# Gated stick-breaking and sliding-window attention block with projections and final norm

A Trainium2 kernel in Tile, and a series of changes to it. Each change is traced through the code, then its result is given.

The kernel handles 2048 tokens as four groups of 512, in two halves of two groups each. In each half it scales and projects the input, runs sliding-window attention (`window`) and stick-breaking attention (`stick`) woven with projection matmuls, and then computes gate tiles in pairs by a seven-product block scheme (`seven`) on high and low float32r parts. PE runs in code order throughout, while Activation, DVE, GpSimd and the DMA queue follow scheduler order except inside `manual_schedule` blocks that list them. Weights, temporaries and accumulators come from tagged pools with few slots, such as `wh` and `wl` with three, `tmp` with seven, `xs` with four and the PSUM tags with one or two. A tile takes its slot at its first write and gives it back after its last reader, so slot counts and the order of the code together decide what can proceed.

## The inputs

The reference program's inputs, by name, type and shape:

~~~text
x: float32 [1, 2048, 1024]
meta_tokens: float32 [16, 1024]
norm_gain: float32 [1, 1024]
w_in: float32 [1, 1024, 6400]
w_branch_sb: float32 [1, 512, 1024]
w_branch_swa: float32 [1, 1024, 1024]
w_out: float32 [1, 1024, 1024]
attn_sinks: float32 [1, 16]
final_norm_gain: float32 [1024]
~~~

## The kernel

This version passes the check below. Parts that the changes do not touch are left out, as marked.

~~~python
from contextlib import ExitStack
import concourse.bass as bass
import concourse.tile as tile
from concourse import mybir
from concourse._compat import with_exitstack
F32 = mybir.dt.float32
F32R = mybir.dt.float32r
I32 = mybir.dt.int32
BF16 = mybir.dt.bfloat16
AF = mybir.ActivationFunctionType
ALU = mybir.AluOpType
AX = mybir.AxisListType
PSUM = bass.MemoryType.PSUM
DRAM = bass.MemoryType.DRAM
P = 128
D = 1024
KT = D // P
SEQ = 2048
NM = 16
GT = 512
RW = GT + NM
NB = SEQ // P
EPS = 1e-6
LT = 5
REST = ((11, 14), (16, 18))
PLAIN = 18
XS = 4
QB = 4
MID = 3
XP = (3, 7)
HS = True
SR = (1.05, 1.09)
ULAG = 3
AB = 6
QW = 6.0
C_SBQ, C_SBK, C_SBV, C_SWQ, C_SWK, C_SWV, C_SBZ, C_SWZ, C_GSB, C_GSW = (
    0, 512, 1024, 1536, 2560, 2688, 2816, 3328, 4352, 5376)
def f32(ap):
    return ap.bitcast(F32)
@with_exitstack
def tile_kernel(ctx, tc, x, xt, meta, metat, gain, w_in, w_sb, w_sw, w_out, sinks, fgain,
                cost, sint, ident_c, sel_c, out):
    nc = tc.nc
    V, A, G, T = nc.vector, nc.scalar, nc.gpsimd, nc.tensor
    def DMA(dst, src):
        nc.sync.dma_start(*(t.bitcast(F32) if t.dtype == F32R else t for t in (dst, src)))
    ctx.enter_context(tc.manual_schedule(engines={mybir.EngineType.PE}))
    cp = ctx.enter_context(tc.tile_pool(name="const", bufs=1, side="left"))
    dp = ctx.enter_context(tc.tile_pool(name="dram", bufs=1, space=DRAM))
    pp = ctx.enter_context(tc.tile_pool(name="ps", bufs=1, space=PSUM))
    def ps(tag):
        return pp.tile([P, 512], F32, tag=tag, name="ps_" + tag, bufs={"g": 2, "z": 2, "zm": 1, "t": 2, "o": 1}[tag])
    A.preload_act_table_set("natural_log_exp_and_others")
    ident = cp.tile([P, P], F32, name="ident")
    gn = cp.tile([P, KT], F32, name="gn")
    sel = cp.tile([P, 2, P], I32, name="sel")
    skb = cp.tile([P, 16], F32, name="skb")
    def late_consts():
        for i in range(2):
            DMA(sel[:, i, :], sel_c)
        DMA(skb, sinks.to_broadcast([P, 16]))
    vm = cp.tile([P, 4, P], F32R, name="vm")
    wm = [cp.tile([P, GT], F32R, name=f"wm{i}") for i in range(2)]
    vn = cp.tile([P, 4], F32, name="vn")
    vf = cp.tile([P, 16], F32, name="vf")
    mx = cp.tile([P, KT, 48], F32R, name="mx")
    mcs = cp.tile([P, 40], F32, name="mcs")
    for t in (vm, mx):
        V.memset(f32(t), 0.0)
    def dram(name, shape, dt=F32):
        return dp.tile(shape, dt, tag=name, name=name)
# ... lines 72 to 83 left out
    vsplit, hsplit = [False], [True]
    def split(h, l, src):
        if hsplit[0]:
            A.copy(h, src)
        else:
            G.tensor_scalar(h, src, 1.0, 1.0, op0=ALU.mult, op1=ALU.mult)
        (V if vsplit[0] else G).tensor_tensor(l, src, f32(h), op=ALU.subtract)
    def evac_split(h, l, acc, scale=1.0):
        A.activation(h, acc, AF.Copy, scale=scale)
        V.scalar_tensor_tensor(l, acc, scale, f32(h), op0=ALU.mult, op1=ALU.subtract)
    def rsqrt(r, ssq, pool, mid=lambda: None, t=None):
# ... lines 95 to 98 left out
        if t is None:
            t = pool.tile([P, 4], F32, tag="nwt", name="nwt", bufs=2)[:r.shape[0], :r.shape[1]]
# ... lines 101 to 119 left out
    def chain(*gens):
        for g in gens:
            yield from g
    def drain(*gens):
        for _ in chain(*gens):
            pass
    wp = ctx.enter_context(tc.tile_pool(name="w", bufs=1, side="right"))
    kept = {}
    put_off, ready = [], {}
    def load(c0, w=w_in):
        raw = wp.tile([P, KT, P], F32, tag="raw", name="raw", bufs=2)[:, :w.shape[2], :]
        DMA(raw, w[c0 // P])
        return raw
    def weights(c0, w=w_in, raw=None, split=split):
# ... lines 134 to 136 left out
        wh, wl = (wp.tile([P, KT, P], F32R, tag=t, name=t, bufs=3)[:, :n, :] for t in ("wh", "wl"))
# ... lines 138 to 152 left out
    def rings():
        lp = cst.enter_context(tc.tile_pool(name="cl", bufs=1, side="left"))
        return lambda dt=F32R: lp.tile([P, GT], dt, tag="L", name="ringl", bufs=32)
    def gated(src, zz, keys, ring, stg):
        out, rest = {}, None
        for k, g in keys:
# ... lines 159 to 172 left out
    def finish(ringl, osw, first):
        cp = cst.enter_context(tc.tile_pool(name="wb", bufs=1, side="right"))
        banks = iter(range(1 << 30))
        def bank():
            return ps("gzt"[next(banks) % 3])
        def ringr(n, dt=F32R):
            return cp.tile([P, GT], dt, tag=f"R{n}", name="ringr", bufs=16)
        def small(tag, bufs):
            return cp.tile([P, GT], F32, tag=tag, name=tag, bufs=bufs)
        fg = cp.tile([P, D], F32, name="fg")
        DMA(fg, fgain.to_broadcast([P, D]))
        small("gt", 3), ringr(0), ringr(1)
        cp.tile([P, 48], F32, name="padr")
# ... lines 186 to 192 left out
        for half, groups in enumerate(halves):
# ... lines 194 to 228 left out
            for g in groups:
                for ts_ in ((0, 1, 2), (3,)) if g == groups[0] else ((0, 1), (2, 3)):
                    res, ssq = {}, {}
                    end = (half, g, ts_[-1]) == (1, groups[1], 3)
                    for ch in range(2):
                        cs = slice(ch * GT, (ch + 1) * GT)
                        for t in ts_:
                            row = g * GT + t * P
                            if ch == 0:
                                res[t] = cp.tile([P, D], F32, tag="xr", name="res", bufs=3)
# ... lines 239 to 248 left out
                            sq = cp.tile([P, GT], mybir.dt.bfloat16, tag="a", name="sq", bufs=AB)
                            if ch == 0:
                                ssq[t] = cp.tile([P, 2], F32, tag="ssq", name="ssq2", bufs=4)
# ... lines 252 to 255 left out
                            if end and t == 3:
                                V.tensor_tensor(r, r, fg[:, cs], op=ALU.mult)
                                if ch == 0:
                                    s0 = cp.tile([P, 1], F32, tag="rs", name="rs2", bufs=4)
                                    V.tensor_scalar(s0, ssq[t][:, 0:1], 1.0 / D, EPS, op0=ALU.mult, op1=ALU.add)
                    for t in ts_:
                        row = g * GT + t * P
                        if end and t == 3:
                            s1 = ssq[t][:, 1:2]
                            rs, u = (cp.tile([P, 1], F32, tag="rs", name="rs2", bufs=4) for _ in range(2))
# ... lines 266 to 278 left out
                        rs = cp.tile([P, 1], F32, tag="rs", name="rs2", bufs=4)
# ... lines 280 to 289 left out
    xp = fst.enter_context(tc.tile_pool(name="x", bufs=1, side="right"))
    tp = fst.enter_context(tc.tile_pool(name="tmp", bufs=1, side="right"))
    xh, xl = {}, {}
    def tmp(dt=F32, rows=P):
        return tp.tile([rows, GT], dt, tag="tmp", name="tmp", bufs=7)
    def ring_x(dt=F32):
        return tp.tile([P, GT], dt, tag="xs", name="xs", bufs=XS)
    def sums():
        return tp.tile([P, 2, 4], F32, tag="ssq", name="ssq", bufs=3)
    def squares(src, rows, n):
        ssq = sums()
        for i in range(n):
# ... lines 302 to 306 left out
    def scales(ssq, rows, n, tag="rs", mid=lambda: None):
        V.tensor_tensor(ssq[:rows, 0, :n], ssq[:rows, 0, :n], ssq[:rows, 1, :n], op=ALU.add)
        rs = tp.tile([P, 4], F32, tag=tag, name="rs", bufs=2)
        rsqrt(rs[:rows, :n], ssq[:rows, 0, :n], tp, mid)
        return rs
    def spread(rs, rows, n):
        acc = ps("t")
        for i in range(n):
            T.transpose(acc[:, i * rows:(i + 1) * rows], rs[:rows, i:i + 1].to_broadcast([rows, P]), ident[:rows, :rows])
        return acc[:, :n * rows]
    def scale_rows(rs, rb=None):
        if rb is None:
            rb = tp.tile([P, GT], F32, tag="rb", name="rb", bufs=1)
        A.copy(rb, spread(rs, P, 4))
        return rb
    def x_tiles(key, n):
        xh[key] = xp.tile([P, KT, GT], F32R, tag=f"xh{n}", name="xh")
        xl[key] = xp.tile([P, KT, GT], F32R, tag=f"xl{n}", name="xl")
    def normal(g, k, t, rb):
        V.scalar_tensor_tensor(t, t, gn[:, k:k + 1], rb, op0=ALU.mult, op1=ALU.mult)
        A.copy(xh[g][:, k, :], t)
        yield
        V.tensor_tensor(xl[g][:, k, :], t, f32(xh[g][:, k, :]), op=ALU.subtract)
# ... lines 330 to 356 left out
    def gemm_meta(pm, w):
        for k in range(KT):
            for t in w:
                T.matmul(pm[:48, :P], lhsT=mx[:, k, :], rhs=t[:, k, :], start=k == 0 and t is w[0],
                         stop=k == KT - 1 and t is w[1])
    def meta_sum(pm):
        t = tp.tile([NM, P], F32, tag="ms", name="ms", bufs=2)
        A.copy(t, pm[32:48, :P])
        V.tensor_tensor(t, pm[0:NM, :P], t, op=ALU.add)
        return t
    def meta_cols(ms, bank="zm"):
        tr = ps(bank)
        T.transpose(tr[:, :NM], ms, ident[:NM, :NM])
        return tr[:, :NM]
    def col_tile(w, g, use, first=False, bank="g", mbank="zm"):
        acc = ps(bank)
        pm = ps(mbank) if first else None
        yield from gemm(acc, w, g, pm)
        use(g, acc, None if pm is None else meta_sum(pm))
        yield 0.65
    spare = [False]
    held_ms = {}
    def load_held():
        for p in range(2):
            held_ms[p] = tp.tile([NM, P], F32, tag="msh", name="msh", bufs=2)
            DMA(held_ms[p], msd[p])
        pending.extend(held)
    def low(acc):
        return acc.bitcast(F32R) if spare[0] else tmp(F32R)
    def sb_k(p):
        def use(g, acc, ms):
            h, l = tmp(F32R), low(acc)
            evac_split(h, l, acc)
            for i, t in enumerate((h, l)):
                DMA(kd[p][g][i][:, :GT], t)
            if ms is not None:
                def later():
                    mc = meta_cols(held_ms[p] if p < 2 else ms, "t" if p < 2 else "zm")
                    h, l = tmp(F32R)[:, :NM], tmp(F32R)[:, :NM]
                    A.copy(h, mc)
                    V.tensor_tensor(l, mc, f32(h), op=ALU.subtract)
                    for i, t in enumerate((h, l)):
                        DMA(kd[p][3][i][:, GT:], t)
                pending.append(later)
        return weights(C_SBK + p * P), use, True
    def sb_q(p):
        def use(g, acc, ms):
            h, l = tmp(F32R), low(acc)
            evac_split(h, l, acc, 0.125)
            DMA(qd[p][g][0], h)
            DMA(qd[p][g][1], l)
        return weights(C_SBQ + p * P), use, False
# ... lines 409 to 417 left out
    def meta_rows(ms, hv, lv):
        mv = ms.rearrange("p (a d) -> p a d", a=2)
        A.copy(hv, mv)
        V.tensor_tensor(lv, mv, f32(hv), op=ALU.subtract)
    pending, soon, late = [], [], []
    def flush(queue):
        todo = queue[:]
        del queue[:]
        for f in todo:
            f()
    def flush_all():
        while soon or late or pending:
            for queue in (soon, late, pending):
                flush(queue)
    def sb_v(p):
        def use(g, acc, ms):
            t, d = tmp(), tmp()
            A.copy(t, acc)
            V.tensor_tensor(d[:, :GT - 1], t[:, 1:], acc[:, :GT - 1], op=ALU.subtract)
            f0 = p % 2 * 8
            A.copy(vf[:, f0 + g % 2 * 4:f0 + g % 2 * 4 + 4], t.rearrange("p (b q) -> p b q", b=4)[:, :, 0])
            def join(nxt):
                V.tensor_tensor(d[:, GT - 1:], nxt, t[:, GT - 1:], op=ALU.subtract)
                if g % 2 == 0:
                    A.copy(vn[:, p:p + 1], t[:, 0:1])
            def rows():
                tr = ps("zm")
                for i in range(4):
                    T.transpose(tr[:, i * P:(i + 1) * P], d[:, i * P:(i + 1) * P], ident)
                if g < 2:
                    vt = wp.tile([P, 4, 2, P], F32R, tag="raw", name="vt", bufs=2)
                else:
                    vt = tp.tile([P, 4, 2, P], F32R, tag="vt", name="vt", bufs=1)
                evac_split(vt[:, :, :, 0:64], vt[:, :, :, 64:128], tr.rearrange("p (b a d) -> p b a d", b=4, a=2))
                DMA(vd[p][g].rearrange("a p b d -> p b a d"), vt)
            def firsts():
                tr = ps("t")
                T.transpose(tr[:8, :P], vf[:, f0:f0 + 8], ident)
                vb = tmp(F32R)
                for i, t in enumerate((vb[:8, :P], vb[:8, P:2 * P])):
                    if i == 0:
                        A.copy(t, tr[:8, :P])
                    else:
                        V.tensor_tensor(t, tr[:8, :P], f32(vb[:8, :P]), op=ALU.subtract)
                    DMA(vm[96 + 8 * i:104 + 8 * i, p], t)
            def meta():
                mc = meta_cols(ms)
                m = tmp()
                mv, md = m[:, :NM + 1], m[:, 32:64]
                G.memset(m[:, NM:64], 0.0)
                A.copy(mv[:, :NM], mc)
                for a in range(2):
                    r = slice(64 * a, 64 * a + 64)
                    V.tensor_tensor(md[r, NM * a:NM * (a + 1)], mv[r, 1:], mv[r, :NM], op=ALU.subtract)
                join(mv[:, 0:1])
                def turned():
                    tr = ps("t")
                    T.transpose(tr[:32, :P], md, ident)
                    A.copy(vm[0:32, p], tr[:32, :P])
                    V.tensor_tensor(vm[64:96, p], tr[:32, :P], f32(vm[0:32, p]), op=ALU.subtract)
                    A.copy(vm[32:64, p], f32(vm[0:32, p]))
                    rows()
                soon.append(turned)
            if ms is None:
                join(vn[:, p:p + 1] if g % 2 else vf[:, f0 + 4:f0 + 5])
            pending.append(rows if ms is None else meta)
            if g % 2 == 0:
                pending.append(lambda: late.append(firsts))
        return weights(C_SBV + p * P), use, "back"
    def gate(c0, dst, silu):
        def use(g, acc, ms):
            e = tmp()
            A.activation(e, acc, AF.Sigmoid)
            if silu:
                V.tensor_tensor(e, acc, e, op=ALU.mult)
            DMA(dst[g], e)
        return weights(c0), use, False
    def sums_of_x(bp, groups):
# ... lines 496 to 498 left out
        for t in ("s4h", "s4l"):
            bp.tile([P, KT // 2, P], F32R, tag=t, name=t, bufs=2)
        for n in ("t4", "t1", "t3", "t2"):
            q[n] = [bp.tile([P, KT // 2, GT], F32R, tag=n + e, name=n + e) for e in "hl"]
        def whole(n, k):
            t = tmp()
            V.tensor_tensor(t, f32(q[n][0][:, k, :]), f32(q[n][1][:, k, :]), op=ALU.add)
            return t
        def parted(n, k, t):
            h, l = (u[:, k, :] for u in q[n])
            A.copy(h, t)
            V.tensor_tensor(l, t, f32(h), op=ALU.subtract)
        ks = range(KT // 2)
        held = [], []
        for k in ks:
            b11, b12, b22 = (whole(n, k) for n in ("11", "12", "22"))
            t3, t1 = ring_x(), ps(("t", "t", "o", "zm")[k])
            V.tensor_tensor(t3, b22, b12, op=ALU.subtract)
            V.tensor_tensor(b22, t3, b11, op=ALU.add)
            parted("t2", k, b22)
            V.tensor_tensor(t1, b12, b11, op=ALU.subtract)
            held[0].append(t1)
            held[1].append(t3)
        yield q
        for n, ts in zip(("t1", "t3"), held):
            for k in ks:
                parted(n, k, ts[k])
        for k in ks:
            b21, (t2h, t2l) = whole("21", k), (f32(t[:, k, :]) for t in q["t2"])
            V.tensor_tensor(b21, b21, t2h, op=ALU.subtract)
            V.tensor_tensor(b21, b21, t2l, op=ALU.subtract)
            parted("t4", k, b21)
        yield q
    def pair_weights(bp, ca, cb, plain, first):
        t1, t3, t2 = ([wp.tile([P, KT, P], F32R, tag=t, name=t, bufs=3) for t in ("wh", "wl")] for _ in range(3))
        t4 = [bp.tile([P, KT // 2, P], F32R, tag=t, name=t, bufs=2) for t in ("s4h", "s4l")]
        lo, hi = slice(0, KT // 2), slice(KT // 2, KT)
        key = w_in.name, ca, cb
        if key in kept:
            for ts, ks in zip((t1, t3, t2, t4), kept[key]):
                for t, k in zip(ts, ks):
                    DMA(t, k)
        else:
            a, b = load(ca), load(cb)
            s = tp.tile([P, KT, P], F32, tag="vt", name="s", bufs=1)
            def parts(hl, t):
                A.copy(hl[0], t)
                V.tensor_tensor(hl[1], t, f32(hl[0]), op=ALU.subtract)
            parts(t1, a)
            V.tensor_tensor(s[:, hi], a[:, lo], b[:, lo], op=ALU.subtract)
            V.tensor_tensor(s[:, lo], b[:, hi], s[:, hi], op=ALU.subtract)
            parts(t3, s)
            V.tensor_tensor(a[:, lo], a[:, lo], s[:, lo], op=ALU.add)
            V.tensor_tensor(a[:, hi], a[:, hi], s[:, lo], op=ALU.subtract)
            parts(t2, a)
            parts(t4, b[:, hi])
            if plain:
                t5 = [(ring_x if first else tmp)(F32R).rearrange("p (k c) -> p k c", k=KT // 2) for _ in range(2)]
                parts(t5, b[:, lo])
                for c in (ca, cb):
                    kept[w_in.name, c] = [dram(f"{e}_{w_in.name}_{c}", [P, KT, P], F32R) for e in "hl"]
                for k, t in zip(kept[w_in.name, ca], t1):
                    DMA(k, t)
                for k, t, u in zip(kept[w_in.name, cb], t5, t4):
                    DMA(k[:, lo], t)
                    DMA(k[:, hi], u)
            else:
                kept[key] = []
                for n, ts in enumerate((t1, t3, t2, t4)):
                    kept[key].append([dram(f"p{n}{e}_{ca}", list(t.shape), F32R) for e, t in zip("hl", ts)])
                    for k, t in zip(kept[key][n], ts):
                        DMA(k, t)
        w = {"22": t4}
        for (n, n2), t in ((("11", "12"), t1), (("s2", "s3"), t3), (("s1", "s4"), t2)):
            w[n], w[n2] = ([u[:, c] for u in t] for c in (lo, hi))
        return w
    def seven(w, b, tag, use, lead):
        def product(acc, n, m, first, last):
            (wh, wl), (bh, bl) = w[n], b[m]
            for k in range(KT // 2):
                for i, (l, r) in enumerate(((wh, bh), (wh, bl), (wl, bh))):
                    T.matmul(acc, lhsT=l[:, k, :], rhs=r[:, k, :], start=first and k == i == 0,
                             stop=k == KT // 2 - 1 and i == 2, skip_group_check=not (first and last))
        a0, p1 = ps("g"), tmp()
        product(a0, "11", "11", True, lead)
        A.copy(p1, a0)
        if lead:
            a3 = ps(tag)
            product(a3, "12", "21", True, True)
            t = tmp()
            V.tensor_tensor(t, a3, p1, op=ALU.add)
            use(0, 0, t)
        yield
        a1, a2 = ps("z"), ps("t")
        u2, u3 = tmp(), tmp()
        product(a1, "s2", "t2", True, False)
        V.tensor_tensor(u2, a1, p1, op=ALU.add)
        if not lead:
            product(a0, "12", "21", False, True)
            use(0, 0, a0)
        a3 = ps(tag)
        product(a2, "s1", "t1", True, False)
        product(a1, "s3", "t3", False, True)
        V.tensor_tensor(u3, a1, p1, op=ALU.add)
        product(a3, "22", "t4", True, True)
        V.tensor_tensor(p1, a2, u3, op=ALU.add)
        V.tensor_tensor(u3, a3, u3, op=ALU.add)
        use(1, 1, p1)
        use(1, 0, u3)
        yield
        product(a2, "s4", "22", False, True)
        V.tensor_tensor(u2, a2, u2, op=ALU.add)
        use(0, 1, u2)
    def gate_pair(bp, ga, gb, groups, q, tag, plain, lead):
        tiles = ga, gb
        def use(m, n, t):
            c0, dst, silu, src = tiles[m]
            e = tmp()
            A.activation(e, t, AF.Sigmoid)
            if silu:
                V.tensor_tensor(e, t, e, op=ALU.mult)
            o = ring_x()
            DMA(o, src[groups[n]])
            V.tensor_tensor(e, e, o, op=ALU.mult)
            DMA(dst[groups[n]], e)
        w = pair_weights(bp, ga[0], gb[0], plain, lead)
        yield
        yield from seven(w, q, tag, use, lead)
    def in_line(pairs):
        for n, g in enumerate(pairs):
            if n == 0:
                next(g)
                yield n
                next(g)
            next(g)
            if n + 1 < len(pairs):
                next(pairs[n + 1])
                next(pairs[n + 1])
            drain(g)
            yield n
    def tiles_by_tile(makes, groups, meta=False):
        for mk in makes:
            w, use, wants = mk()
            for n, g in enumerate(reversed(groups) if wants == "back" else groups):
                yield from lagged(col_tile(w, g, use, meta and wants and n == 0))
    def by_group(ts, groups):
        for g in groups:
            for w, use, _ in ts:
                yield from lagged(col_tile(w, g, use))
    def lagged(gen):
        for n, c in enumerate(gen):
            yield c
            if n in (2, 4, 6):
                flush({2: soon, 4: late, 6: pending}[n])
    waiting = []
    def then(f):
        if hold[0]:
            waiting.append(f)
        else:
            f()
    hold = [False]
    def window(half, groups, sp):
        kk = sp.tile([P, 4, 9 * P], F32R, name="kk")
        vv = sp.tile([P, 9, 2, P], F32R, name="vv")
        ct = sp.tile([P, 2 * GT], F32, name="ct")
        sn = sp.tile([P, 2 * GT], F32, name="sn")
        DMA(ct, cost[:, groups[0] * GT:(groups[0] + 2) * GT])
        DMA(sn, sint[:, groups[0] * GT:(groups[0] + 2) * GT])
        sp.tile([P, 2, GT], F32R, tag="q", name="q", bufs=QB)
        for t in ("ph", "pl", "ch", "cl"):
            sp.tile([P, 4, P], F32R, tag=t, name=t, bufs=1)
        sp.tile([P, 2, GT], F32, tag="os", name="os", bufs=1)
# ... lines 671 to 676 left out
        else:
            DMA(kk[:, :, 8 * P:], ksv)
            DMA(vv[:, 8].rearrange("p a d -> p (a d)"), vsv)
        def rope(acc, c, s, t, u, scale):
            for o in range(0, P, 64):
                A.activation(u[o:o + 32], acc[o + 32:o + 64], AF.Copy, scale=scale)
# ... lines 683 to 695 left out
        def cols(n):
            return slice(n * GT, (n + 1) * GT)
        def sw_k():
            def use(g, acc, ms):
                n = g - groups[0]
                t = tmp()
                rope(acc, ct[:, cols(n)], sn[:, cols(n)], t, tmp(), 1.0)
                then(lambda: put_k(t, n * GT, GT))
                if ms is not None:
                    def later():
                        t, u = (tmp()[:, :NM] for _ in range(2))
                        rope(meta_cols(ms, "t"), cm, sm, t, u, 1.0)
                        put_k(t, 8 * P, NM)
                    pending.append(later)
            return weights(C_SWK), use, True
        def sw_v():
            def use(g, acc, ms):
                n = g - groups[0]
                rows = to_rows(acc, vv[:, 4 * n:4 * n + 4, :, 0:64], vv[:, 4 * n:4 * n + 4, :, 64:128])
                def later():
                    rows()
                    if ms is not None:
                        meta_rows(ms, vv[:NM, 8, :, 0:64], vv[:NM, 8, :, 64:128])
                    if half == 0 and n == 0:
                        DMA(ksv, kk[:, :, 0:P])
                        DMA(vsv, vv[:, 0].rearrange("p a d -> p (a d)"))
                pending.append(later)
            return weights(C_SWV), use, True
        qs = {}
        def sw_q(p):
            def use(g, acc, ms):
                n = g - groups[0]
                t = tmp()
                rope(acc, ct[:, cols(n)], sn[:, cols(n)], t, tmp(), 0.125)
                q = sp.tile([P, 2, GT], F32R, tag="q", name="q", bufs=QB)
                def put_q():
                    for a in range(2):
                        r = slice(64 * a, 64 * a + 64)
                        o = slice(64 - 64 * a, 128 - 64 * a)
                        A.copy(q[r, a, :], t[r])
                        V.tensor_tensor(q[o, a, :], t[r], f32(q[r, a, :]), op=ALU.subtract)
                then(put_q)
                qs[p, g] = q, clock[0] + QW
            return weights(C_SWQ + p * P), use, False
        def scores(s, g, i, st):
            kv = s // 2
            blk = 4 * (g - groups[0]) + i
            sc = sp.tile([P, 4, P + 1], F32, tag="sc", name="sc", bufs=4)
# ... lines 744 to 758 left out
            nm, den = (sp.tile([P, 4], F32, tag=t, name=t, bufs=2) for t in ("nm", "den"))
# ... lines 760 to 775 left out
        def turn(s, g, i, st):
            tr = ps("t")
            for hh in range(4):
                T.transpose(tr[:, hh * P:(hh + 1) * P], st["sc"][:, hh, :P], ident)
            ph, pl, ch, cl = (sp.tile([P, 4, P], F32R, tag=t, name=t, bufs=1) for t in ("ph", "pl", "ch", "cl"))
            evac_split(ph, pl, tr.rearrange("p (a k) -> p a k", a=4))
            for full, cur in ((ph, ch), (pl, cl)):
                G.affine_select(out=cur, in_=f32(full), pattern=[[0, 4], [-1, P]],
                                compare_op=ALU.is_ge, fill=0.0, base=0, channel_multiplier=1)
            st["p"] = (ph, pl, ch, cl)
        def values(s, g, i, st):
            kv = s // 2
            blk = 4 * (g - groups[0]) + i
            if i == 0:
                os_[0] = sp.tile([P, 2, GT], F32, tag="os", name="os", bufs=1)
# ... lines 791 to 799 left out
            for a in range(2):
                V.tensor_tensor(os_[0][64 * a:64 * a + 64, :, i * P:(i + 1) * P],
                                ov[:, :, a, :], tv[:, :, a, :], op=ALU.add)
            if i == 3:
                for pr in range(2):
# ... lines 805 to 807 left out
        def attend():
            units = [(s, g, i, {}) for s in range(4) for g in groups for i in range(4)]
            n = len(units)
            for u in range(n + ULAG):
                if u >= ULAG:
                    turn(*units[u - ULAG])
                yield 1.25
                if u < n:
                    last = 2 * units[u][0] + 1, units[u][1]
                    while last not in qs or (clock[0] < qs[last][1] and not ending):
                        yield 0
                    scores(*units[u])
                    if u < 4:
                        differences(2 * u)
                    yield 0.9
                if u >= ULAG:
                    values(*units[u - ULAG])
        return sw_k, sw_v, sw_q, attend, ending
    def stick(groups, bp, squared=()):
        kt, vc = {}, {}
        rows_of = {}
        mask, xq = [], []
        bp.tile([P, 4, P], F32R, tag="v", name="vc", bufs=5)
        for t, name, n in (("q1", "q1", 2), ("q2", "q2", 2), ("wh", "wth", 3), ("wl", "wtl", 3)):
            bp.tile([P, GT], F32R, tag=t, name=name, bufs=n)
# ... lines 833 to 839 left out
        def load_kv(h, g):
            p, a = divmod(h, 2)
            r = slice(64 * a, 64 * a + 64)
            if h not in kt:
                if h == 1:
                    bp.tile([P, 40], F32, name="pad")
                kt[h] = bp.tile([P, (4 - groups[0]) * GT + NM], F32R, tag=f"k{h % 2}", name="kt", bufs=1)
            for c in range(g, 4):
                if (h, c) in vc:
                    continue
                c0 = (c - groups[0]) * GT
                cs = slice(c0, c0 + GT + (NM if c == 3 else 0))
                DMA(kt[h][0:64, cs], kd[p][c][0][r])
                DMA(kt[h][64:128, cs], kd[p][c][1][r])
                v = vc[h, c] = bp.tile([P, 4, P], F32R, tag="v", name="vc", bufs=5)
                DMA(v, vd[p][c][a])
        def load_q(h, g):
            p, a = divmod(h, 2)
            r = slice(64 * a, 64 * a + 64)
            q1 = bp.tile([P, GT], F32R, tag="q1", name="q1", bufs=2)
            q2 = bp.tile([P, GT], F32R, tag="q2", name="q2", bufs=2)
            for t in range(2):
                DMA(q1[64 * t:64 * t + 64], qd[p][g][t][r])
                DMA(q2[64 * t:64 * t + 64], qd[p][g][1 - t][r])
            return q1, q2
        state = {}
        pairs = {}
        def pair(h, g):
            if (h // 2, g) not in pairs:
                pairs[h // 2, g] = ring_x()[:, :P].rearrange("p (j a m) -> p j a m", j=4, a=2), ring_x()
            return pairs[h // 2, g]
        def row(h, g, n, j):
            if n == j == 0:
                load_kv(h, g)
                state[h, g] = {"q": load_q(h, g), "last": {}}
                n1 = len(state) - 1
                for t, acc in xq:
                    A.activation(t, t, AF.Square, accum_out=acc)
                del xq[:]
                if n1 > 5:
                    for src, acc in squared[2 * n1 - 12:2 * n1 - 10]:
                        t = bp.tile([P, GT], F32, tag="xq", name="xq", bufs=4)
                        DMA(t, src)
                        xq.append((t, acc))
            st = state[h, g]
            last = st["last"]
            b0 = 4 * (g + n) + j
            nb = min(4, NB - b0)
            end = b0 + nb == NB
            w = nb * P + (NM if end and nb < 4 else 0)
            k0 = (b0 - 4 * groups[0]) * P
            own = end and nb == 4
            z = ps("z")
            zm = ps("zm") if own else None
            parts = [(z, 0, w // 2), (zm, w // 2, w + NM)] if own else [(z, 0, w)]
            w = parts[-1][2]
            for t, qt in enumerate(st["q"]):
                lq = qt[:, j * P:(j + 1) * P]
                for acc, a, b in parts:
                    T.matmul(acc[:, :b - a], lhsT=lq, rhs=kt[h][:, k0 + a:k0 + b], start=t == 0, stop=t == 1)
            r = bp.tile([P, RW], F32, tag="row", name="row", bufs=12)
            for acc, a, b in parts:
                A.activation(r[:, a:b], acc[:, :b - a], AF.Sigmoid, scale=-1.0)
            if not mask:
                mask.append(bp.tile([P, RW], BF16, name="mask"))
                G.memset(mask[0], 0.0)
                G.affine_select(out=mask[0][:, :P], in_=mask[0][:, :P], pattern=[[1, P]], compare_op=ALU.is_ge,
                                fill=1.0, base=-1, channel_multiplier=-1)
            if n == 0:
                V.tensor_tensor_scan(r[:, :w], r[:, :w], mask[0][:, :w], 1.0, op0=ALU.mult, op1=ALU.max)
            else:
                V.tensor_tensor_scan(r[:, :w], r[:, :w], r[:, :w], last[j], op0=ALU.mult, op1=ALU.min)
            last[j] = r[:, w - 1:w]
            rows_of[h, g, n, j] = r
            if end:
                G.tensor_copy(pair(h, g)[0][:, j, h % 2], r[:, w - NM:w])
        def turn(h, g, n, i):
            i = 3 - i if n == 0 else i
            nr = i + 1 if n == 0 else 4
            tr = ps("t")
            for j in range(nr):
                k0 = (i - j) % 4 * P
                T.transpose(tr[:, j * P:(j + 1) * P], rows_of[h, g, n - (j > i), j][:, k0:k0 + P], ident)
            m = nr * P
            wh = bp.tile([P, GT], F32R, tag="wh", name="wth", bufs=3)
            wl = bp.tile([P, GT], F32R, tag="wl", name="wtl", bufs=3)
            evac_split(wh[:, :m], wl[:, :m], tr[:, :m])
            av_todo.append((h, g, vc[h, g + n][:, i, :], wh[:, :m], wl[:, :m], n == 0 and i == 3, i == (0 if g == 3 else 3) and g + n == 3))
        def turn_meta(h, g):
            tr = ps("t")
# ... lines 930 to 933 left out
            A.copy(w[64:96], f32(w[0:32]))
            av_todo.append((h, g, vm[:, h // 2, :], w, None, False, False))
        def values():
            h, g, v, wh, wl, first, last = av_todo.pop(0)
            st = state[h, g]
            if first:
                st["o"] = ps("o")
            o = st["o"]
            if wl is None:
                acc = ps("zm")
                T.matmul(acc, lhsT=v, rhs=wh, start=True, stop=True)
# ... lines 945 to 948 left out
            for r in (wh, wl):
                T.matmul(o[:, :n], lhsT=v, rhs=r, start=first and r is wh, stop=last and r is wl)
            if last:
                p, a = divmod(h, 2)
                t, both = tmp(), pair(h, g)[1]
                A.copy(t, o)
                V.tensor_tensor(both[64 * a:64 * a + 64], t[0:64], t[64:128], op=ALU.add)
                if a:
                    V.tensor_tensor(both, st["m"], both, op=ALU.add)
                    DMA(od[p][g], both)
            return 0.43
        steps = [(h, g, n, j) for h in range(8) for g in reversed(groups) for n in range(4 - g) for j in range(4)]
        n = len(steps)
        turned = []
        for s in range(n + LT + 3):
            if s < n:
                row(*steps[s])
                yield 0.45 if s > LT else 1.0
            t = s - LT
            if 0 <= t < n:
                if sum(steps[t][1:3]) == steps[t][3] == 3 and steps[t][0] % 2:
                    turn_meta(*steps[t][:2])
                    turned.append(s)
                    yield 0.43
                turn(*steps[t])
                turned.append(s)
                yield 0.43
            while av_todo and turned[0] < s - 1:
                del turned[0]
                yield values()
    sbt = [lambda p=p, f=f: f(p) for f, p in ((sb_k, 0), (sb_k, 1), (sb_q, 0), (sb_v, 0), (sb_v, 1), (sb_q, 1),
                                              (sb_k, 2), (sb_v, 2), (sb_q, 2), (sb_k, 3), (sb_v, 3), (sb_q, 3))]
    plain = ([(C_GSB + p * P, gs[p], False, None) for p in range(8)] + [(C_GSW + p * P, gw[p], False, None) for p in range(8)])
    silu = ([(C_SBZ + p * P, zs[p], True, od[p]) for p in range(4)] + [(C_SWZ + p * P, zw[p], True, ow[p]) for p in range(8)])
    gss = ([*plain[:14], *silu, *plain[14:]], [*plain[:12], *silu[:4], *plain[12:14], *silu[4:], *plain[14:]])
    gts_of = [[lambda s=s: gate(*s[:3]) for s in order] for order in gss]
    halves = ([2, 3], [0, 1])
    g0, g1 = halves[0]
    hand = ExitStack()
    hand.enter_context(tc.manual_schedule(engines={mybir.EngineType.DVE}))
    with (tc.tile_pool(name="start", bufs=1, side="left") as bp,
          tc.manual_schedule(engines={mybir.EngineType.Activation, mybir.EngineType.SP})):
        hsplit[0] = vsplit[0] = True
        raws, accs, ms = [], {}, [None] * 3
        def unscaled(g, k, t):
            DMA(t, xt[g, k])
            uh, ul = xh["u", g][:, k, :], xl["u", g][:, k, :]
            A.activation(uh, t, AF.Copy, scale=gn[:, k:k + 1])
            V.scalar_tensor_tensor(ul, t, gn[:, k:k + 1], f32(uh), op0=ALU.mult, op1=ALU.subtract)
        def wide(g, i):
            t = bp.tile([P, D], F32, tag="row0", name="row0", bufs=3)
            DMA(t, x[g * GT + i * P:g * GT + (i + 1) * P, :])
            return t
        def square(t, ssq, i, f=0):
            A.activation(t, t, AF.Square, accum_out=ssq[:, f, i:i + 1])
        def products(g, n, tag):
            accs[g, n] = ps(tag)
            drain(gemm(accs[g, n], ts[n][0], ("u", g)))
        def meta_product(n):
            pm = ps("zm")
            gemm_meta(pm, ts[n][0])
            ms[n] = meta_sum(pm)
        def scaled(g, n, rb):
            t = tmp()
            V.tensor_tensor(t, accs[g, n], rb, op=ALU.mult)
            return t
        def in_turns(*gens):
            live = list(gens)
            while live:
                live = [i for i in live if next(i, i) is not i]
# ... lines 1019 to 1026 left out
            def rest():
                A.copy(wh[:, b], raw[:, b])
                G.tensor_tensor(wl[:, b], raw[:, b], f32(wh[:, b]), op=ALU.subtract)
# ... lines 1030 to 1035 left out
        for k in range(KT):
            raws.append(bp.tile([P, GT], F32, tag="raw0", name="raw0", bufs=KT))
# ... lines 1038 to 1059 left out
        xh["u", g1] = bp.tile([P, KT, GT], F32R, tag="uh", name="uh")
        xl["u", g1] = bp.tile([P, KT, GT], F32R, tag="ul", name="ul")
        for k in range(KT):
            unscaled(g1, k, bp.tile([P, GT], F32, tag="raw1", name="raw1", bufs=4) if k < 4 else tmp())
        rb0 = scale_rows(rs, bp.tile([P, GT], F32, tag="rb0", name="rb0"))
# ... lines 1065 to 1074 left out
        def last_weights(n):
            c = (C_SWK, C_SWV)[n]
            ready[c] = weights(c, raw=raw2[n])
# ... lines 1078 to 1100 left out
        pair = wp.tile([P, KT, P], F32, tag="raw", name="raw", bufs=2).rearrange("p k c -> p (k c)")
# ... lines 1102 to 1127 left out
    for half, groups in enumerate(halves):
        gts = gts_of[half]
        with tc.tile_pool(name=f"swa{half}", bufs=1, side="left") as sp:
# ... lines 1131 to 1135 left out
            if not m:
                prep(groups[1], rs)
                A.activation(tp.tile([P, 4], F32, tag="nwt", name="nwt", bufs=2)[:, :1], xl[groups[1]][:, 0, 0:1], AF.Exp, scale=0.0)
# ... lines 1139 to 1165 left out
            side = attend()
            weave(main, side, 4 * 2.15 / 20.8 * SR[half])
            ending.append(1)
            drain(side)
            flush_all()
        with tc.tile_pool(name=f"sb{half}", bufs=1, side="left") as bp:
            hsplit[0] = vsplit[0] = True
            next_sums = {g: sums() for g in halves[1]} if half == 0 else {}
            side = stick(groups, bp, [(x[g * GT + i * P:g * GT + (i + 1) * P, f * GT:(f + 1) * GT], ssq[:, f, i:i + 1])
                                      for g, ssq in next_sums.items() for i in range(4) for f in range(2)])
            ahead = 3 - half
            drain(tiles_by_tile(gts[1:ahead], groups))
            rest, pairs0 = REST[half]
            cost_sb = 8 * sum(4 * (4 - g) for g in groups) * 1.31 + 8 * 0.75
            ratio = cost_sb / ((rest - ahead) * 10.4)
            weave(tiles_by_tile(gts[ahead:rest], groups), side, ratio)
            drain(side)
        with tc.tile_pool(name=f"pairs{half}", bufs=1, side="left") as bp:
            ts = [mk() for mk in gts[rest:pairs0]]
            sums_q = sums_of_x(bp, groups)
            tq = next(sums_q)
            for n, (w, use, _) in enumerate(ts):
                for i, g in enumerate(groups):
                    drain(lagged(col_tile(w, g, use, bank="gz"[i])))
            order = gss[half]
            todo = in_line([gate_pair(bp, order[n], order[n + 1], groups, tq, ("o", "zm")[n // 2 % 2],
                                      half == 0 and n < PLAIN, n == pairs0) for n in range(pairs0, 26, 2)])
            next(todo)
            next(sums_q)
            for n in todo:
                if half == 0 and n == 4:
                    t, u = (tmp()[:, :8] for _ in range(2))
                    for n, ssq in enumerate(next_sums.values()):
                        V.tensor_tensor(t[:, 4 * n:4 * n + 4], ssq[:, 0], ssq[:, 1], op=ALU.add)
                    rs = tp.tile([P, 8], F32, tag="rs8", name="rs", bufs=1)
                    rsqrt(rs, t, tp, t=u)
                    rs0, rs1 = rs[:, :4], rs[:, 4:]
        if half == 0:
            rb = scale_rows(rs0)
            ts = [mk() for mk in gts[26:]]
# ... lines 1206 to 1208 left out
        else:
# ... lines 1210 to 1212 left out
            for mk in gts[26:]:
                if mk is gts[-1]:
                    with tc.manual_schedule(engines={mybir.EngineType.Activation}):
                        drain(tiles_by_tile([mk], groups))
                        A.preload_act_table_set("natural_log_exp_and_others")
# ... lines 1218 to 1221 left out
            osw.update(gated(zw, None, todo, ringl, tmp))
    first = weights(0, w_sw)
    fst.close()
    finish(ringl, osw, first)
    cst.close()
_OUT = (2048, 1024)
def kernel(**inputs):
# ... lines 1229 to 1238 left out
    def col_tiles(w):
        return w.reshape(w.shape[0] // P, P, w.shape[1] // P, P).transpose(2, 1, 0, 3)
    arrays = {
# ... lines 1242 to 1252 left out
        "cost": np.tile(np.cos(ang).astype(np.float32), (4, 1)),
        "sint": np.tile(np.concatenate([-sin, sin]), (2, 1)),
# ... lines 1255 to 1259 left out
    args = [nc.dram_tensor(f"in_{k}", v.shape, mybir.dt.from_np(v.dtype), kind="ExternalInput").ap()
            for k, v in arrays.items()]
    args.append(nc.dram_tensor("out_0", _OUT, F32, kind="ExternalOutput").ap())
# ... lines 1263 to 1267 left out
~~~

## The check

Each version is built for the chip and then run in the instruction-level simulator with its race detector on. The run must end, and the outputs must be finite and agree with the reference within bounds. A version can fail by a data race (a PSUM bank conflict among them), a semaphore race, a deadlock, NaN or inf, wrong values, a read of memory that it has not written, or a refusal by the build. The simulator fills memory that was never written with NaN and refuses most reads of bytes that still belong to an earlier tile. Tile gives a tile its slot at its first write; tiles of one tag take their slots in the order in which the code first writes them, while other ready work may be reordered; a deadlock over slots is found when the kernel is built.

## Change 1, to the kernel above

~~~diff
--- before.py
+++ after.py
@@ -527,14 +527,18 @@
             b21, (t2h, t2l) = whole("21", k), (f32(t[:, k, :]) for t in q["t2"])
             V.tensor_tensor(b21, b21, t2h, op=ALU.subtract)
             V.tensor_tensor(b21, b21, t2l, op=ALU.subtract)
-            parted("t4", k, b21)
+            held[0].append(b21)
         yield q
-    def pair_weights(bp, ca, cb, plain, first):
+        for k, t in zip(ks, held[0][KT // 2:]):
+            parted("t4", k, t)
+        yield q
+    def pair_weights(bp, ca, cb, plain):
         t1, t3, t2 = ([wp.tile([P, KT, P], F32R, tag=t, name=t, bufs=3) for t in ("wh", "wl")] for _ in range(3))
         t4 = [bp.tile([P, KT // 2, P], F32R, tag=t, name=t, bufs=2) for t in ("s4h", "s4l")]
         lo, hi = slice(0, KT // 2), slice(KT // 2, KT)
         key = w_in.name, ca, cb
         if key in kept:
+            yield
             for ts, ks in zip((t1, t3, t2, t4), kept[key]):
                 for t, k in zip(ts, ks):
                     DMA(t, k)
@@ -548,12 +552,13 @@
             V.tensor_tensor(s[:, hi], a[:, lo], b[:, lo], op=ALU.subtract)
             V.tensor_tensor(s[:, lo], b[:, hi], s[:, hi], op=ALU.subtract)
             parts(t3, s)
+            yield
             V.tensor_tensor(a[:, lo], a[:, lo], s[:, lo], op=ALU.add)
             V.tensor_tensor(a[:, hi], a[:, hi], s[:, lo], op=ALU.subtract)
             parts(t2, a)
             parts(t4, b[:, hi])
             if plain:
-                t5 = [(ring_x if first else tmp)(F32R).rearrange("p (k c) -> p k c", k=KT // 2) for _ in range(2)]
+                t5 = [ring_x(F32R).rearrange("p (k c) -> p k c", k=KT // 2) for _ in range(2)]
                 parts(t5, b[:, lo])
                 for c in (ca, cb):
                     kept[w_in.name, c] = [dram(f"{e}_{w_in.name}_{c}", [P, KT, P], F32R) for e in "hl"]
@@ -572,7 +577,7 @@
         for (n, n2), t in ((("11", "12"), t1), (("s2", "s3"), t3), (("s1", "s4"), t2)):
             w[n], w[n2] = ([u[:, c] for u in t] for c in (lo, hi))
         return w
-    def seven(w, b, tag, use, lead):
+    def seven(w, b, tag, use, lead, between):
         def product(acc, n, m, first, last):
             (wh, wl), (bh, bl) = w[n], b[m]
             for k in range(KT // 2):
@@ -587,13 +592,16 @@
             product(a3, "12", "21", True, True)
             t = tmp()
             V.tensor_tensor(t, a3, p1, op=ALU.add)
-            use(0, 0, t)
         yield
         a1, a2 = ps("z"), ps("t")
         u2, u3 = tmp(), tmp()
         product(a1, "s2", "t2", True, False)
         V.tensor_tensor(u2, a1, p1, op=ALU.add)
-        if not lead:
+        if lead:
+            between()
+            use(0, 0, t)
+            yield
+        else:
             product(a0, "12", "21", False, True)
             use(0, 0, a0)
         a3 = ps(tag)
@@ -609,7 +617,7 @@
         product(a2, "s4", "22", False, True)
         V.tensor_tensor(u2, a2, u2, op=ALU.add)
         use(0, 1, u2)
-    def gate_pair(bp, ga, gb, groups, q, tag, plain, lead):
+    def gate_pair(bp, ga, gb, groups, q, tag, plain, lead, between):
         tiles = ga, gb
         def use(m, n, t):
             c0, dst, silu, src = tiles[m]
@@ -621,18 +629,24 @@
             DMA(o, src[groups[n]])
             V.tensor_tensor(e, e, o, op=ALU.mult)
             DMA(dst[groups[n]], e)
-        w = pair_weights(bp, ga[0], gb[0], plain, lead)
+        w = yield from pair_weights(bp, ga[0], gb[0], plain)
         yield
-        yield from seven(w, q, tag, use, lead)
+        yield from seven(w, q, tag, use, lead, between)
     def in_line(pairs):
         for n, g in enumerate(pairs):
             if n == 0:
                 next(g)
                 yield n
+                with tc.manual_schedule(engines={mybir.EngineType.DVE}):
+                    next(g)
+                    next(g)
+                    next(pairs[1])
+                    next(g)
+            else:
                 next(g)
-            next(g)
+                if n + 1 < len(pairs):
+                    next(pairs[n + 1])
             if n + 1 < len(pairs):
-                next(pairs[n + 1])
                 next(pairs[n + 1])
             drain(g)
             yield n
@@ -868,17 +882,19 @@
             if (h // 2, g) not in pairs:
                 pairs[h // 2, g] = ring_x()[:, :P].rearrange("p (j a m) -> p j a m", j=4, a=2), ring_x()
             return pairs[h // 2, g]
+        def row_tile():
+            return bp.tile([P, RW], F32, tag="row", name="row", bufs=15 if squared else 12)
         def row(h, g, n, j):
             if n == j == 0:
+                state[h, g] = {"q": load_q(h, g), "last": {}}
                 load_kv(h, g)
-                state[h, g] = {"q": load_q(h, g), "last": {}}
                 n1 = len(state) - 1
                 for t, acc in xq:
                     A.activation(t, t, AF.Square, accum_out=acc)
                 del xq[:]
                 if n1 > 5:
                     for src, acc in squared[2 * n1 - 12:2 * n1 - 10]:
-                        t = bp.tile([P, GT], F32, tag="xq", name="xq", bufs=4)
+                        t = row_tile()[:, :GT]
                         DMA(t, src)
                         xq.append((t, acc))
             st = state[h, g]
@@ -897,7 +913,7 @@
                 lq = qt[:, j * P:(j + 1) * P]
                 for acc, a, b in parts:
                     T.matmul(acc[:, :b - a], lhsT=lq, rhs=kt[h][:, k0 + a:k0 + b], start=t == 0, stop=t == 1)
-            r = bp.tile([P, RW], F32, tag="row", name="row", bufs=12)
+            r = row_tile()
             for acc, a, b in parts:
                 A.activation(r[:, a:b], acc[:, :b - a], AF.Sigmoid, scale=-1.0)
             if not mask:
@@ -1189,7 +1205,7 @@
                     drain(lagged(col_tile(w, g, use, bank="gz"[i])))
             order = gss[half]
             todo = in_line([gate_pair(bp, order[n], order[n + 1], groups, tq, ("o", "zm")[n // 2 % 2],
-                                      half == 0 and n < PLAIN, n == pairs0) for n in range(pairs0, 26, 2)])
+                                      half == 0 and n < PLAIN, n == pairs0, lambda: next(sums_q)) for n in range(pairs0, 26, 2)])
             next(todo)
             next(sums_q)
             for n in todo:
~~~

The change splits `pair_weights` and the lead path of `seven` into more steps, defers `parted("t4", ...)` to `between`, interleaves the first two pairs in manual DVE order, and loads squares through the `row` tag. Two things are to be checked: whether the `row` slots suffice for scan rows and square inputs together, and whether the second pair's `wh`/`wl` writes can get slots at their place in the DVE order.

Scan rows and square inputs both go through `row_tile`, with 15 slots while `squared` is not empty. `turn` runs `LT` = 5 steps behind `row` and reads row k up to turn k + 3, so nine rows are live. Two square inputs and the two before them make 13, which fits.

In `in_line`, DVE keeps code order: the first pair's `t2`, its `seven` up to the first `yield`, `next(pairs[1])`, then `V.tensor_tensor(u2, a1, p1, op=ALU.add)`. The first pair fills three `wh` slots. Its `t1` is last read by `product(a3, "12", "21", True, True)`, and the second pair's `t1` takes that slot. The second pair's `t3` needs the slot of the first `t3` or `t2`.

On PE, also in code order, "s3" ends `t3` and the later "s4" ends `t2`. `product(a1, "s3", "t3", False, True)` rewrites `a1`, so it waits for the `u2` add. That add stands on DVE behind the subtraction of `parts(t3, s)`, which reads the `wh` tile that has no slot. The circle is closed.

Verdict: it deadlocks.

Result: the version deadlocked.

~~~text
DeadlockException: Deadlock detected!
Tile wh_7513 (needed by I-7528, InstTensorCopy from kernel.py::549) is waiting for a slot of tag 'wh' (without tag= or offset=, a tile's tag is its name) of pool 'w' (bufs=3); all of that tag's slots are held by wh_7410, wh_7412, wh_7511.
Tile raw_7682 (needed by I-7683, InstDMACopy from kernel.py::46) is waiting for a slot of tag 'raw' (without tag= or offset=, a tile's tag is its name) of pool 'w' (bufs=2); all of that tag's slots are held by raw_7519, raw_7680.
Tile xs_7745 (needed by I-7746, InstDMACopy from kernel.py::46) is waiting for a slot of tag 'xs' (without tag= or offset=, a tile's tag is its name) of pool 'tmp' (bufs=4); all of that tag's slots are held by xs_7558, xs_7626, xs_7633, xs_7653.
[cut]
~~~

## Change 2, to the kernel above

~~~diff
--- before.py
+++ after.py
@@ -527,14 +527,18 @@
             b21, (t2h, t2l) = whole("21", k), (f32(t[:, k, :]) for t in q["t2"])
             V.tensor_tensor(b21, b21, t2h, op=ALU.subtract)
             V.tensor_tensor(b21, b21, t2l, op=ALU.subtract)
-            parted("t4", k, b21)
+            held[0].append(b21)
         yield q
-    def pair_weights(bp, ca, cb, plain, first):
+        for k, t in zip(ks, held[0][KT // 2:]):
+            parted("t4", k, t)
+        yield q
+    def pair_weights(bp, ca, cb, plain):
         t1, t3, t2 = ([wp.tile([P, KT, P], F32R, tag=t, name=t, bufs=3) for t in ("wh", "wl")] for _ in range(3))
         t4 = [bp.tile([P, KT // 2, P], F32R, tag=t, name=t, bufs=2) for t in ("s4h", "s4l")]
         lo, hi = slice(0, KT // 2), slice(KT // 2, KT)
         key = w_in.name, ca, cb
         if key in kept:
+            yield
             for ts, ks in zip((t1, t3, t2, t4), kept[key]):
                 for t, k in zip(ts, ks):
                     DMA(t, k)
@@ -548,12 +552,13 @@
             V.tensor_tensor(s[:, hi], a[:, lo], b[:, lo], op=ALU.subtract)
             V.tensor_tensor(s[:, lo], b[:, hi], s[:, hi], op=ALU.subtract)
             parts(t3, s)
+            yield
             V.tensor_tensor(a[:, lo], a[:, lo], s[:, lo], op=ALU.add)
             V.tensor_tensor(a[:, hi], a[:, hi], s[:, lo], op=ALU.subtract)
             parts(t2, a)
             parts(t4, b[:, hi])
             if plain:
-                t5 = [(ring_x if first else tmp)(F32R).rearrange("p (k c) -> p k c", k=KT // 2) for _ in range(2)]
+                t5 = [ring_x(F32R).rearrange("p (k c) -> p k c", k=KT // 2) for _ in range(2)]
                 parts(t5, b[:, lo])
                 for c in (ca, cb):
                     kept[w_in.name, c] = [dram(f"{e}_{w_in.name}_{c}", [P, KT, P], F32R) for e in "hl"]
@@ -572,7 +577,7 @@
         for (n, n2), t in ((("11", "12"), t1), (("s2", "s3"), t3), (("s1", "s4"), t2)):
             w[n], w[n2] = ([u[:, c] for u in t] for c in (lo, hi))
         return w
-    def seven(w, b, tag, use, lead):
+    def seven(w, b, tag, use, lead, between):
         def product(acc, n, m, first, last):
             (wh, wl), (bh, bl) = w[n], b[m]
             for k in range(KT // 2):
@@ -587,13 +592,16 @@
             product(a3, "12", "21", True, True)
             t = tmp()
             V.tensor_tensor(t, a3, p1, op=ALU.add)
-            use(0, 0, t)
         yield
         a1, a2 = ps("z"), ps("t")
         u2, u3 = tmp(), tmp()
         product(a1, "s2", "t2", True, False)
         V.tensor_tensor(u2, a1, p1, op=ALU.add)
-        if not lead:
+        if lead:
+            between()
+            use(0, 0, t)
+            yield
+        else:
             product(a0, "12", "21", False, True)
             use(0, 0, a0)
         a3 = ps(tag)
@@ -609,7 +617,7 @@
         product(a2, "s4", "22", False, True)
         V.tensor_tensor(u2, a2, u2, op=ALU.add)
         use(0, 1, u2)
-    def gate_pair(bp, ga, gb, groups, q, tag, plain, lead):
+    def gate_pair(bp, ga, gb, groups, q, tag, plain, lead, between):
         tiles = ga, gb
         def use(m, n, t):
             c0, dst, silu, src = tiles[m]
@@ -621,16 +629,23 @@
             DMA(o, src[groups[n]])
             V.tensor_tensor(e, e, o, op=ALU.mult)
             DMA(dst[groups[n]], e)
-        w = pair_weights(bp, ga[0], gb[0], plain, lead)
+        w = yield from pair_weights(bp, ga[0], gb[0], plain)
         yield
-        yield from seven(w, q, tag, use, lead)
+        yield from seven(w, q, tag, use, lead, between)
     def in_line(pairs):
         for n, g in enumerate(pairs):
             if n == 0:
                 next(g)
                 yield n
+                with tc.manual_schedule(engines={mybir.EngineType.DVE}):
+                    next(g)
+                    next(g)
+                    next(pairs[1])
+                    next(g)
+            else:
                 next(g)
-            next(g)
+                if n + 1 < len(pairs):
+                    next(pairs[n + 1])
             if n + 1 < len(pairs):
                 next(pairs[n + 1])
                 next(pairs[n + 1])
@@ -868,17 +883,19 @@
             if (h // 2, g) not in pairs:
                 pairs[h // 2, g] = ring_x()[:, :P].rearrange("p (j a m) -> p j a m", j=4, a=2), ring_x()
             return pairs[h // 2, g]
+        def row_tile():
+            return bp.tile([P, RW], F32, tag="row", name="row", bufs=15 if squared else 12)
         def row(h, g, n, j):
             if n == j == 0:
+                state[h, g] = {"q": load_q(h, g), "last": {}}
                 load_kv(h, g)
-                state[h, g] = {"q": load_q(h, g), "last": {}}
                 n1 = len(state) - 1
                 for t, acc in xq:
                     A.activation(t, t, AF.Square, accum_out=acc)
                 del xq[:]
                 if n1 > 5:
                     for src, acc in squared[2 * n1 - 12:2 * n1 - 10]:
-                        t = bp.tile([P, GT], F32, tag="xq", name="xq", bufs=4)
+                        t = row_tile()[:, :GT]
                         DMA(t, src)
                         xq.append((t, acc))
             st = state[h, g]
@@ -897,7 +914,7 @@
                 lq = qt[:, j * P:(j + 1) * P]
                 for acc, a, b in parts:
                     T.matmul(acc[:, :b - a], lhsT=lq, rhs=kt[h][:, k0 + a:k0 + b], start=t == 0, stop=t == 1)
-            r = bp.tile([P, RW], F32, tag="row", name="row", bufs=12)
+            r = row_tile()
             for acc, a, b in parts:
                 A.activation(r[:, a:b], acc[:, :b - a], AF.Sigmoid, scale=-1.0)
             if not mask:
@@ -1189,7 +1206,7 @@
                     drain(lagged(col_tile(w, g, use, bank="gz"[i])))
             order = gss[half]
             todo = in_line([gate_pair(bp, order[n], order[n + 1], groups, tq, ("o", "zm")[n // 2 % 2],
-                                      half == 0 and n < PLAIN, n == pairs0) for n in range(pairs0, 26, 2)])
+                                      half == 0 and n < PLAIN, n == pairs0, lambda: next(sums_q)) for n in range(pairs0, 26, 2)])
             next(todo)
             next(sums_q)
             for n in todo:
~~~

The change makes `pair_weights` a generator, holds the `b21` tiles until `between` runs in `seven`, orders the first pair's DVE work by hand, and moves the `xq` tiles to the `row` tag. Two things are to be checked: whether the second pair's `t3` can get `wh`/`wl` slots before DVE reaches the `u2` add, and whether the seven `tmp` slots cover every tile live until `between`.

`wh` and `wl` have three slots each, and the first pair fills them with `t1`, `t3` and `t2`. The manual DVE block runs `next(g)` for `t2` and `t4`, `next(g)` for the first part of `seven`, `next(pairs[1])` through `parts(t3, s)`, and then the `next(g)` that adds `u2`. DVE therefore meets the second pair's `t3` subtraction ahead of that add. Only the first pair's `t1` has been given up by then, and the second pair's `t1` has its slot.

The next slot comes free after `product(a1, "s3", "t3", False, True)` on PE; "s4", the last reader of `t2`, is later in PE's code order. "s3" accumulates into `a1`, which the `u2` add must read first. The add is behind the subtraction, the subtraction needs the slots, and the slots need "s3".

In `tmp`, four `b21` tiles, `p1`, `t` and `u2` make seven of seven, and `u3` is first written after `between`. That count fits, but the circle over `wh` stops DVE short of the `u2` add.

Verdict: it deadlocks.

Result: the version deadlocked.

~~~text
DeadlockException: Deadlock detected!
Tile wh_7513 (needed by I-7528, InstTensorCopy from kernel.py::549) is waiting for a slot of tag 'wh' (without tag= or offset=, a tile's tag is its name) of pool 'w' (bufs=3); all of that tag's slots are held by wh_7410, wh_7412, wh_7511.
Tile raw_7772 (needed by I-7773, InstDMACopy from kernel.py::46) is waiting for a slot of tag 'raw' (without tag= or offset=, a tile's tag is its name) of pool 'w' (bufs=2); all of that tag's slots are held by raw_7519, raw_7770.
Tile xs_7704 (needed by I-7705, InstDMACopy from kernel.py::46) is waiting for a slot of tag 'xs' (without tag= or offset=, a tile's tag is its name) of pool 'tmp' (bufs=4); all of that tag's slots are held by xs_7558, xs_7641, xs_7648, xs_7668.
[cut]
~~~

## Change 3, to the kernel above

~~~diff
--- before.py
+++ after.py
@@ -826,7 +826,7 @@
     def stick(groups, bp, squared=()):
         kt, vc = {}, {}
         rows_of = {}
-        mask, xq = [], []
+        mask, xq, ones = [], [], [None]
         bp.tile([P, 4, P], F32R, tag="v", name="vc", bufs=5)
         for t, name, n in (("q1", "q1", 2), ("q2", "q2", 2), ("wh", "wth", 3), ("wl", "wtl", 3)):
             bp.tile([P, GT], F32R, tag=t, name=name, bufs=n)
@@ -856,8 +856,8 @@
         def load_q(h, g):
             p, a = divmod(h, 2)
             r = slice(64 * a, 64 * a + 64)
-            q1 = bp.tile([P, GT], F32R, tag="q1", name="q1", bufs=2)
-            q2 = bp.tile([P, GT], F32R, tag="q2", name="q2", bufs=2)
+            q1, q2 = ((bp.tile([P, GT], F32R, tag=t, name=t, bufs=2) for t in ("q1", "q2")) if state
+                      else (ring_x(F32R) for _ in range(2)))
             for t in range(2):
                 DMA(q1[64 * t:64 * t + 64], qd[p][g][t][r])
                 DMA(q2[64 * t:64 * t + 64], qd[p][g][1 - t][r])
~~~

The change makes `load_q` take its first pair of query tiles in each `stick` from `ring_x` instead of tags `q1` and `q2`, and adds an unused list `ones`. Two things are to be checked: whether the four `xs` slots serve these two tiles and the tiles of `pair` without a circular wait, and whether `state` is empty at exactly the first `load_q` call.

`ring_x` has `XS` = 4 slots. In the first half `steps` opens with head 0, group 3, whose four rows read the two new query tiles, last at step 3. The `xs` tiles are first written in this order: the two queries, `pair(0, 3)[0]` at step 0, `pair(0, 2)[0]` at step 8, `pair(0, 3)[1]` in `values` at step 10. The fifth needs a query slot. The step 3 matmuls that free it read only queries and `kt`, so nothing waits back.

In the second half group 1 comes first, with 12 rows. The queries and both tiles of `pair(0, 1)` make four, and the fifth, `pair(0, 0)[0]`, comes at step 24, after the last query read at step 11.

`state` starts as `{}` in each `stick`. `state[h, g] = {"q": load_q(h, g), "last": {}}` calls `load_q` before it stores the key, and no other printed line adds one. The first call alone finds `state` empty; later calls use `q1` and `q2` with two slots each. F32R and F32 tiles have the same size, and `ones` is never read.

Verdict: it passes the check.

Result: the version passed the check.

## Change 4, to the kernel above

~~~diff
--- before.py
+++ after.py
@@ -527,14 +527,18 @@
             b21, (t2h, t2l) = whole("21", k), (f32(t[:, k, :]) for t in q["t2"])
             V.tensor_tensor(b21, b21, t2h, op=ALU.subtract)
             V.tensor_tensor(b21, b21, t2l, op=ALU.subtract)
-            parted("t4", k, b21)
+            held[0].append(b21)
         yield q
-    def pair_weights(bp, ca, cb, plain, first):
+        for k, t in zip(ks, held[0][KT // 2:]):
+            parted("t4", k, t)
+        yield q
+    def pair_weights(bp, ca, cb, plain):
         t1, t3, t2 = ([wp.tile([P, KT, P], F32R, tag=t, name=t, bufs=3) for t in ("wh", "wl")] for _ in range(3))
         t4 = [bp.tile([P, KT // 2, P], F32R, tag=t, name=t, bufs=2) for t in ("s4h", "s4l")]
         lo, hi = slice(0, KT // 2), slice(KT // 2, KT)
         key = w_in.name, ca, cb
         if key in kept:
+            yield
             for ts, ks in zip((t1, t3, t2, t4), kept[key]):
                 for t, k in zip(ts, ks):
                     DMA(t, k)
@@ -548,12 +552,13 @@
             V.tensor_tensor(s[:, hi], a[:, lo], b[:, lo], op=ALU.subtract)
             V.tensor_tensor(s[:, lo], b[:, hi], s[:, hi], op=ALU.subtract)
             parts(t3, s)
+            yield
             V.tensor_tensor(a[:, lo], a[:, lo], s[:, lo], op=ALU.add)
             V.tensor_tensor(a[:, hi], a[:, hi], s[:, lo], op=ALU.subtract)
             parts(t2, a)
             parts(t4, b[:, hi])
             if plain:
-                t5 = [(ring_x if first else tmp)(F32R).rearrange("p (k c) -> p k c", k=KT // 2) for _ in range(2)]
+                t5 = [ring_x(F32R).rearrange("p (k c) -> p k c", k=KT // 2) for _ in range(2)]
                 parts(t5, b[:, lo])
                 for c in (ca, cb):
                     kept[w_in.name, c] = [dram(f"{e}_{w_in.name}_{c}", [P, KT, P], F32R) for e in "hl"]
@@ -572,7 +577,7 @@
         for (n, n2), t in ((("11", "12"), t1), (("s2", "s3"), t3), (("s1", "s4"), t2)):
             w[n], w[n2] = ([u[:, c] for u in t] for c in (lo, hi))
         return w
-    def seven(w, b, tag, use, lead):
+    def seven(w, b, tag, use, lead, between):
         def product(acc, n, m, first, last):
             (wh, wl), (bh, bl) = w[n], b[m]
             for k in range(KT // 2):
@@ -587,13 +592,16 @@
             product(a3, "12", "21", True, True)
             t = tmp()
             V.tensor_tensor(t, a3, p1, op=ALU.add)
-            use(0, 0, t)
         yield
         a1, a2 = ps("z"), ps("t")
         u2, u3 = tmp(), tmp()
         product(a1, "s2", "t2", True, False)
         V.tensor_tensor(u2, a1, p1, op=ALU.add)
-        if not lead:
+        if lead:
+            between()
+            use(0, 0, t)
+            yield
+        else:
             product(a0, "12", "21", False, True)
             use(0, 0, a0)
         a3 = ps(tag)
@@ -609,7 +617,7 @@
         product(a2, "s4", "22", False, True)
         V.tensor_tensor(u2, a2, u2, op=ALU.add)
         use(0, 1, u2)
-    def gate_pair(bp, ga, gb, groups, q, tag, plain, lead):
+    def gate_pair(bp, ga, gb, groups, q, tag, plain, lead, between):
         tiles = ga, gb
         def use(m, n, t):
             c0, dst, silu, src = tiles[m]
@@ -621,16 +629,24 @@
             DMA(o, src[groups[n]])
             V.tensor_tensor(e, e, o, op=ALU.mult)
             DMA(dst[groups[n]], e)
-        w = pair_weights(bp, ga[0], gb[0], plain, lead)
+        w = yield from pair_weights(bp, ga[0], gb[0], plain)
         yield
-        yield from seven(w, q, tag, use, lead)
+        yield from seven(w, q, tag, use, lead, between)
     def in_line(pairs):
         for n, g in enumerate(pairs):
             if n == 0:
                 next(g)
+                next(g)
                 yield n
+                with tc.manual_schedule(engines={mybir.EngineType.DVE}):
+                    next(g)
+                    next(g)
+                    next(pairs[1])
+                    next(g)
+            else:
                 next(g)
-            next(g)
+                if n + 1 < len(pairs):
+                    next(pairs[n + 1])
             if n + 1 < len(pairs):
                 next(pairs[n + 1])
                 next(pairs[n + 1])
@@ -1189,7 +1205,7 @@
                     drain(lagged(col_tile(w, g, use, bank="gz"[i])))
             order = gss[half]
             todo = in_line([gate_pair(bp, order[n], order[n + 1], groups, tq, ("o", "zm")[n // 2 % 2],
-                                      half == 0 and n < PLAIN, n == pairs0) for n in range(pairs0, 26, 2)])
+                                      half == 0 and n < PLAIN, n == pairs0, lambda: next(sums_q)) for n in range(pairs0, 26, 2)])
             next(todo)
             next(sums_q)
             for n in todo:
~~~

The change splits `pair_weights` and the lead path of `seven` into more steps, defers `parted("t4", ...)` to `between`, and orders the first pair's products and the second pair's first weights by hand on DVE. Two things are to be checked: whether the held `b21` tiles and `p1`, `t`, `u2` fit the `tmp` slots, and whether the second pair's `t3` can get `wh`/`wl` slots at its DVE position.

`tmp` has seven slots. `held[0][KT // 2:]` is the four `b21` tiles, kept until `between`. `seven` adds `p1`, `t` and `u2`, which makes seven. `u3` is first written after `between()`, and so is the `e` of `use(0, 0, t)`. By then `parted("t4", k, t)` stands ahead of them and reads each `b21` for the last time, so slots come back.

In the manual block DVE runs the first products' `t` add, then the `u2` add and `between()`, then the second pair's `t1` and `t3`, then `seven` up to the `yield` before "s4". The second `t1` takes the slot freed by the "12" product. The second `t3` takes that of the first `t3`, last read by `product(a1, "s3", "t3", False, True)`. That product needs `a1` read by the `u2` add, which DVE has already passed, and `q["t3"]`, written by the `next(sums_q)` before the block. "s1", ahead of it on PE, needs `q["t1"]` from the same call. Nothing behind `t3` on DVE is needed.

The second `t2`, outside the block, waits for "s4"; the "11" product before that reads only `t1`.

Verdict: it passes the check.

Result: the version passed the check.

## Change 5, on top of change 4

~~~diff
--- before.py
+++ after.py
@@ -636,17 +636,9 @@
         for n, g in enumerate(pairs):
             if n == 0:
                 next(g)
+                yield n
                 next(g)
-                yield n
-                with tc.manual_schedule(engines={mybir.EngineType.DVE}):
-                    next(g)
-                    next(g)
-                    next(pairs[1])
-                    next(g)
-            else:
-                next(g)
-                if n + 1 < len(pairs):
-                    next(pairs[n + 1])
+            next(g)
             if n + 1 < len(pairs):
                 next(pairs[n + 1])
                 next(pairs[n + 1])
@@ -884,17 +876,19 @@
             if (h // 2, g) not in pairs:
                 pairs[h // 2, g] = ring_x()[:, :P].rearrange("p (j a m) -> p j a m", j=4, a=2), ring_x()
             return pairs[h // 2, g]
+        def row_tile():
+            return bp.tile([P, RW], F32, tag="row", name="row", bufs=15 if squared else 12)
         def row(h, g, n, j):
             if n == j == 0:
+                state[h, g] = {"q": load_q(h, g), "last": {}}
                 load_kv(h, g)
-                state[h, g] = {"q": load_q(h, g), "last": {}}
                 n1 = len(state) - 1
                 for t, acc in xq:
                     A.activation(t, t, AF.Square, accum_out=acc)
                 del xq[:]
                 if n1 > 5:
                     for src, acc in squared[2 * n1 - 12:2 * n1 - 10]:
-                        t = bp.tile([P, GT], F32, tag="xq", name="xq", bufs=4)
+                        t = row_tile()[:, :GT]
                         DMA(t, src)
                         xq.append((t, acc))
             st = state[h, g]
@@ -913,7 +907,7 @@
                 lq = qt[:, j * P:(j + 1) * P]
                 for acc, a, b in parts:
                     T.matmul(acc[:, :b - a], lhsT=lq, rhs=kt[h][:, k0 + a:k0 + b], start=t == 0, stop=t == 1)
-            r = bp.tile([P, RW], F32, tag="row", name="row", bufs=12)
+            r = row_tile()
             for acc, a, b in parts:
                 A.activation(r[:, a:b], acc[:, :b - a], AF.Sigmoid, scale=-1.0)
             if not mask:
~~~

The change removes the manual DVE block from `in_line`, issues the next pair's weight steps before the current pair's later products, loads queries before keys, and moves the `xq` tiles to the `row` tag. Two things are to be checked: whether the next pair's `wh`/`wl` writes can wait for slots without blocking those products, and whether the `row` slots cover scan rows and square inputs together.

`wh` and `wl` have three slots each, all with the current pair. The next pair's `t1`, `t3` and `t2` now stand in code before the current pair's "s2", "s1", "s3" and "s4". None of these products reads a tile of the next pair, and PE, held to code order, meets the next pair's first matmul after `drain(g)`.

DVE is not held here once the block is gone. The version it starts from already lets `t5` ask for two `xs` slots while four `t3` tiles of `sums_of_x` fill `XS` = 4 and `parted(n, k, ts[k])` frees them only later in code. So the `u2` add goes ahead while the weights wait, and "12", "s3" and "s4" release `t1`, `t3` and `t2`.

`row_tile` gives 15 slots when `squared` has its 16 entries and 12 when it is empty, one value per `stick`. `turn`, five steps behind, reads row k up to turn k + 3, so nine rows live. Two square inputs and the two before them make 13 of 15; without squares, nine of 12.

Verdict: it passes the check.

Result: the version passed the check.
